# A change to a kernel

A Trainium2 kernel in raw Bass. Each change is traced through the code before it is run; then its result is given, and at the end why.

## The inputs

From the reference program:

~~~python
D_MODEL = 2048
BATCH = 1
SEQ = 256
DEPTH = 1
HEAD_DIM = 64
D_MIX = D_MODEL
N_MIX_HEADS = D_MIX // HEAD_DIM
N_CONV_GROUPS = N_MIX_HEADS // 4
N_FOX_HEADS = (N_MIX_HEADS - N_CONV_GROUPS) // 2
N_NSA_HEADS = N_MIX_HEADS - N_CONV_GROUPS - N_FOX_HEADS
NSA_GROUP = 4
N_NSA_KV = N_NSA_HEADS // NSA_GROUP
D_FOX = N_FOX_HEADS * HEAD_DIM
D_NSA = N_NSA_HEADS * HEAD_DIM
D_NSA_KV = N_NSA_KV * HEAD_DIM
D_CONV = N_CONV_GROUPS * HEAD_DIM
IN_SPLITS = (D_FOX, D_FOX, D_FOX, N_FOX_HEADS,
             D_NSA, D_NSA_KV, D_NSA_KV, D_NSA_KV, D_NSA_KV, D_NSA_KV, D_NSA_KV, 3 * N_NSA_HEADS,
             D_CONV, D_CONV)
D_IN = sum(IN_SPLITS)
D_FF = 4 * D_MODEL
Q_BLOCK = 128
CMP_LEN = 32
CMP_STRIDE = 16
SEL_LEN = 64
N_SEL = 16
WINDOW = 512
CONV_WIDTH = 31
N_BUCKETS = 32
MAX_DISTANCE = 128
EPS = 1e-6
NEG = -1e30
BIG = 1e9
kernel_name = "hybrid_fox_nsa_conformer_adaln_trunk"
_drawn_inputs = setup_inputs
def setup_inputs(seed: int = 0) -> dict:
    key = jax.random.key(seed)
    ks = jax.random.split(key, 24)
    n = jax.random.normal
    f32 = jnp.float32
    L, Dh = CMP_LEN, HEAD_DIM
    return {
        "x": n(ks[0], (BATCH, SEQ, D_MODEL), f32),
        "c": n(ks[1], (BATCH, D_MODEL), f32),
        "w_mod": n(ks[2], (DEPTH, D_MODEL, 6 * D_MODEL), f32) * (0.5 * D_MODEL ** -0.5),
        "b_mod": n(ks[3], (DEPTH, 6 * D_MODEL), f32) * 0.02,
        "norm1_g": 1.0 + 0.05 * n(ks[4], (DEPTH, D_MODEL), f32),
        "w_in": n(ks[5], (DEPTH, D_MODEL, D_IN), f32) * D_MODEL ** -0.5,
        "b_f": jax.random.uniform(ks[6], (DEPTH, N_FOX_HEADS), f32, 3.0, 6.0),
        "w_cmp_k": n(ks[7], (DEPTH, L, Dh, Dh), f32) * (L * Dh) ** -0.5,
        "w_cmp_v": n(ks[8], (DEPTH, L, Dh, Dh), f32) * (L * Dh) ** -0.5,
        "pos_cmp": n(ks[9], (DEPTH, L, Dh), f32) * 0.5,
        "conv_w": n(ks[10], (DEPTH, CONV_WIDTH, D_CONV), f32) * CONV_WIDTH ** -0.5,
        "conv_b": n(ks[11], (DEPTH, D_CONV), f32) * 0.02,
        "conv_ln_g": 1.0 + 0.05 * n(ks[12], (DEPTH, D_CONV), f32),
        "conv_ln_b": n(ks[13], (DEPTH, D_CONV), f32) * 0.02,
        "w_out": n(ks[14], (DEPTH, D_MIX, D_MODEL), f32) * D_MIX ** -0.5,
        "norm2_g": 1.0 + 0.05 * n(ks[15], (DEPTH, D_MODEL), f32),
        "w_mlp1": n(ks[16], (DEPTH, D_MODEL, D_FF), f32) * D_MODEL ** -0.5,
        "w_mlp2": n(ks[17], (DEPTH, D_FF, D_MODEL), f32) * D_FF ** -0.5,
        "rel_bias": n(ks[18], (N_BUCKETS, N_NSA_HEADS), f32) * 0.5,
        "final_g": 1.0 + 0.05 * n(ks[19], (D_MODEL,), f32),
    }
def setup_inputs(seed=0):
    import zlib
    import numpy as np
    out = dict(_drawn_inputs(seed))
    spreads = {}
    factors = {'norm1_g': 6.885,
     'b_f': 4.004,
     'conv_b': 29.718,
     'conv_ln_g': 24.863,
     'conv_ln_b': 62.929,
     'rel_bias': 2.702,
     'norm2_g': 4.973,
     'pos_cmp': 3.029}
    for name, (base, spread) in spreads.items():
        noise = np.random.default_rng([zlib.crc32(name.encode()), seed]).standard_normal(out[name].shape)
        drawn = base * np.exp(spread * noise) if base else spread * noise
        out[name] = __import__('jax').numpy.asarray(drawn.astype(out[name].dtype))
    for name, factor in factors.items():
        out[name] = (out[name] * factor).astype(out[name].dtype)
    return out
~~~

## The kernel

This version passes the check below. Parts that the changes do not touch are left out, as marked.

~~~python
import math
from contextlib import ExitStack
import numpy as np
import concourse.bass as bass
from concourse import mybir
P = 128
D = 2048
S = 256
TT = S // P
KT = D // P
FF = 4 * D
HD = 64
NFOX = 12
NNSA = 12
NKV = 3
NCMP = 15
NCMP0 = 7
CMP_STRIDE = 16
CMP_LEN = 32
CONV_W = 31
CT = 4
D_CONV = CT * P
GW = 512
TAIL = 176
NB = 32
NEG = -1e30
SCALE = 8.0
EPS = 1e-6
QUARTERS = 4
HALVES = 8
N_IN = 11
COL_F = 768
COL_G = COL_F + NFOX
COL_V = COL_G + 3 * NNSA
VCOLS = 2 * GW + TAIL
CA, CG, FV, FE, NQ, NS, NC, FA, FB, FC, TL = range(N_IN)
STRAIGHT = (FV, FE, TL)
UNITS = [(g, 0, 1) for g in range(N_IN)]
UNITS += [(g, q, 1) for q in (1, 2) for g in (FA, FB, FC, TL)]
UNITS += [(g, 1, 3) for g in (CA, CG, FV, FE)]
UNITS += [(g, 3, 1) for g in (FA, FB, FC)]
UNITS += [(g, 1, 3) for g in (NQ, NS, NC)]
UNITS += [(TL, 3, 1)]
N_UNITS = len(UNITS)
OPENED = [g not in (FA, FB, FC, TL) or q in (0, 3) for g, q, _ in UNITS]
CLOSED = [g not in (FA, FB, FC, TL) or q in (2, 3) for g, q, _ in UNITS]
COPIED = [u for u, (g, q, n) in enumerate(UNITS) if CLOSED[u] and q + n < 4]
ADDED = [u for u, (g, q, n) in enumerate(UNITS) if CLOSED[u] and q + n == 4]
IN_QUARTERS = [(g, q) for g, first, n in UNITS for q in range(first, first + n)]
N_IN_Q = len(IN_QUARTERS)
FIRST_HALF = [2 * sum(n for _, _, n in UNITS[:u]) for u in range(N_UNITS + 1)]
HALF_AT = [(u, j) for u, (_, _, n) in enumerate(UNITS) for j in range(2 * n)]
IN_HALVES = 2 * N_IN_Q
assert N_IN_Q == 4 * N_IN
def added(g):
    return 1 + [UNITS[u][0] for u in ADDED].index(g)
G_OUT = N_IN
G_MLP = G_OUT + 4
N_GROUPS = G_MLP + 8 * QUARTERS
BPAD = 384
VECTOR_TAPS = [18, 22, 26]
SCALAR_TAPS = [tap for tap in range(CONV_W) if tap not in VECTOR_TAPS]
SUMS = 4 + 8
TAP_HALF = FIRST_HALF[ADDED[1] + 1] + 6
assert TAP_HALF + CONV_W <= IN_HALVES
MOD_FIRST = 8
MOD_G1 = 2 * KT
MOD_H2 = 3 * KT
MOD_G2 = 5 * KT
MODS_IN = [1 + q % 2 for q in range(10)] + [1] + [1] * 8 + [1, 2, 1, 1, 2, 1] + [0] * 19
assert len(MODS_IN) == N_IN_Q
MOD_IN = sum(MODS_IN)
MOD_LEAD = 2
H_AT = {8: 2, 14: 3, 18: 4, 24: 5, 32: 6, 39: 7}
MOD_HEADS = [a for a in range(36) if a not in (9, 10, 11, 12, 13, 16, 24, 28)]
MOD_OUT = [4, 3, 3, 2]
assert MOD_FIRST + MOD_IN + len(MOD_HEADS) + sum(MOD_OUT) == MOD_G2
def view(ap, dims, shift=0):
    return bass.AP(ap.tensor, ap.offset + shift, [list(ap.ap[0])] + [list(d) for d in dims])
def build(nc, x_d, c_d, crow_d, wmod_d, bcol_d, bmod_d, n1_d, n2_d, fg_d, main_d, tail_d, bf_d, wck_d, wcv_d, pos_d,
          convw_d, convb_d, lng_d, lnb_d, rel_d, onehot_d, out_d):
    f32, f32r = mybir.dt.float32, mybir.dt.float32r
    ALU, ACT, AX = mybir.AluOpType, mybir.ActivationFunctionType, mybir.AxisListType
    bias_scratch = nc.dram_tensor("bias_scratch", (NNSA, BPAD), f32, kind="Internal").ap()
    ctx = ExitStack()
    with ctx:
        def sb(name, shape, dt=f32, where=ctx):
            return where.enter_context(nc.sbuf_tensor(name, shape, dt))
        def sem(name):
            return ctx.enter_context(nc.semaphore(name))
# ... lines 91 to 118 left out
        convw = sb("convw", [P, CT, CONV_W])
        convb = sb("convb", [P, CT])
# ... lines 121 to 126 left out
        act_hi = sb("act_hi", [P, KT, S], f32r, region)
        act_lo = sb("act_lo", [P, KT, S], f32r, region)
# ... lines 129 to 150 left out
        conv_in = sb("conv_in", [P, CT, CONV_W - 1 + S], f32, phase)
        conv_y = sb("conv_y", [P, CT, S], f32, phase)
# ... lines 153 to 182 left out
        conv_p = [mix[:, i, 0:CT * S].rearrange("p (k t) -> p k t", k=CT) for i in range(TT)]
# ... lines 184 to 188 left out
        pair = [ctx.enter_context(nc.psum_tensor(f"pair{i}", [P, 2 * GW], f32)) for i in range(4)]
# ... lines 190 to 201 left out
        evac_act = sem("evac_act")
        evac_dve = sem("evac_dve")
        evac_add = sem("evac_add")
# ... lines 205 to 231 left out
        conv_tap = sem("conv_tap")
        conv_sem = sem("conv_sem")
# ... lines 234 to 270 left out
        N_SMALL = 10
        def block_half(tensor, j, width):
            return tensor[(j // 2) % 4][:, (j % 2) * 2 * width:(j % 2 + 1) * 2 * width]
        def result_of(g, bank):
            by_feature = bank[:, :].rearrange("p (k t) -> p k t", k=4)
            if g == CA:
                return conv_in[:, :, CONV_W - 1:], by_feature
            if g == CG:
                return conv_y[:, :, :], by_feature
            if g in STRAIGHT:
                at, width = {FV: (0, GW), FE: (GW, GW), TL: (2 * GW, TAIL)}[g]
                return val[:, :, at:at + width], bank[:, :].rearrange("p (t n) -> p t n", t=TT)[:, :, 0:width]
            at = 4 * (FA, FB, FC, NQ, NS, NC).index(g)
            return z_t[:, at:at + 4, :], by_feature
        def final_part(i):
            return i // 2, slice(i % 2 * (D // 2), (i % 2 + 1) * (D // 2))
# ... lines 287 to 289 left out
            def weights(g, q):
                sp.wait_ge(lo_done, (g - 1) * 8 + 2 * q + 2)
                sp.dma_start(raw[q][:, :], main_d[g * 4 + q, :, :]).then_inc(raw_full[q], 16)
            def weights_in(n):
                if n < 4:
                    sp.wait_ge(mod_step, MOD_FIRST - 4 + n + 2)
                else:
                    sp.wait_ge(lo_done, 2 * (n - 4) + 2)
                g, q = IN_QUARTERS[n]
                if g == TL:
                    sp.dma_start(raw[n % 4][:, 0:4 * TAIL], tail_d[q, :, :]).then_inc(raw_full[n % 4], 16)
                else:
                    sp.dma_start(raw[n % 4][:, :], main_d[n, :, :]).then_inc(raw_full[n % 4], 16)
            def modulation(m, slot):
                if not (isinstance(m, int) and m < MOD_FIRST + 2):
                    sp.wait_ge(mod_step, m)
                sp.dma_start(mod_raw[slot][:, :], wmod_d[m, :, :]).then_inc(mod_full[slot], 16)
# ... lines 307 to 338 left out
            def mlp_loads(q):
                for i in range(8):
                    for r in range(4):
                        weights(q * 8 + (G_MLP + i), r)
                        if i < 4 and r == 1:
                            modulation(q * 4 + (5 * KT + i), i % 2)
# ... lines 345 to 358 left out
            def step(ins):
                nonlocal n
                ins.then_inc(pool_c, 1)
                n += 1
                pool.wait_ge(pool_c, n)
# ... lines 364 to 389 left out
        def _(act):
            A = nc.scalar.activation
# ... lines 392 to 399 left out
            for dst, src in loads:
                act.dma_start(dst, src).then_inc(small_in, 16)
            assert len(loads) == N_SMALL
            def sqrt_table(n):
                act.wait_ge(c_sig, 1)
                A(table[:, n:n + 1], c_tmp[:, 0:1], ACT.Sqrt)
# ... lines 406 to 415 left out
            for tt in range(TT):
                A(x_a[:, tt, :], x_a[:, tt, :], ACT.Copy, scale=rstd[:, tt:tt + 1]).then_inc(xn_ok, 1)
            for b in range(KT // 2):
                act.wait_ge(xt_ps, b + 1)
                A(xn_t[:, 2 * b:2 * b + 2, :], aux[b % 2][:, :].rearrange("p (k t) -> p k t", k=2),
                  ACT.Copy).then_inc(xt_ok, 1)
            def weight_hi(g, j, width=GW):
                act.wait_ge(raw_full[j // 2], (g + (1 + MOD_FIRST // 4)) * 16)
                if not (isinstance(g, int) and g == 0 and j < 4):
                    act.wait_ge(pe_half, g * 8 + j - 3)
                A(w_hi[j % 4][:, 0:2 * width], block_half(raw, j, width), ACT.Copy).then_inc(hi_done, 1)
            def weight_hi_in(n):
                weight_hi(n // 8, n % 8, TAIL if UNITS[HALF_AT[n][0]][0] == TL else GW)
            def scale_shift(b):
                act.wait_ge(col_ok, b + 1)
                if b >= 2:
                    act.wait_ge(h_ready, b - 1)
                for k in (2 * b, 2 * b + 1):
                    A(h_f[b % 2][:, (k % 2) * S:(k % 2 + 1) * S], xn_t[:, k, :], ACT.Identity,
                      bias=m_sum[:, 2 * k:2 * k + 1], scale=scale_h[:, k:k + 1]).then_inc(h_ok, 1)
                act.wait_ge(h_ok, 2 * b + 2)
                A(act_hi[:, 2 * b:2 * b + 2, :], h_f[b % 2][:, :].rearrange("p (k t) -> p k t", k=2), ACT.Copy)\
                    .then_inc(h_hi, 1)
            def bias_rows():
                act.wait_ge(consts, 1)
                act.wait_ge(bias_ps, 1)
                A(bias_p[:, P - 1:P - 1 + S], aux[3][0:NNSA, 0:S], ACT.Copy, scale=SCALE).then_inc(bias_row, 1)
                act.wait_ge(bias_row, 1)
                act.dma_start(bias_scratch[:, :], bias_p[:, :]).then_inc(bias_out, 16)
            def copy_result(u):
                act.wait_ge(pe_half, FIRST_HALF[u + 1])
                dst, src = result_of(UNITS[u][0], pair[u % 4])
                A(dst, src, ACT.Copy).then_inc(evac_act, 1)
            for b in range(2):
                scale_shift(b)
                weight_hi_in(b)
            for n in range(2, IN_HALVES):
                if n == 4:
                    bias_rows()
                for u in COPIED:
                    if n == FIRST_HALF[u + 1] + 3:
                        if u == COPIED[0]:
                            act.wait_ge(bias_out, 16)
                        copy_result(u)
                if n == TAP_HALF - 1:
                    act.wait_ge(evac_add, added(CG))
                    A(conv_y[:, :, :], conv_y[:, :, :], ACT.Sigmoid).then_inc(conv_sig, 1)
                tap = n - TAP_HALF - 1
                if tap in SCALAR_TAPS:
                    i = SCALAR_TAPS.index(tap)
                    act.wait_ge(conv_sem, SCALAR_TAPS[i - 2] + 1 if i > 2 else 1)
                    for ct in range(CT):
                        dst = conv_y[:, ct, :] if tap == 0 else conv_p[i % 2][:, ct, :]
                        last = A(dst, conv_in[:, ct, tap:tap + S], ACT.Copy if tap else ACT.Identity,
                                 scale=convw[:, ct, tap:tap + 1], bias=0.0 if tap else convb[:, ct:ct + 1])
                    last.then_inc(conv_tap, 1)
                if n in H_AT:
                    scale_shift(H_AT[n])
                weight_hi_in(n)
                if n == IN_HALVES - 4:
                    act.wait_ge(evac_add, added(FE))
                    A(gate[:, :, :], val[:, :, COL_G:COL_G + 3 * NNSA], ACT.Sigmoid).then_inc(gate_ok, 1)
                    act.wait_ge(lf_in, 1)
                    A(lf[1][:, :, :], lf[1][:, :, :], ACT.Exp, scale=-1.0).then_inc(lf_exp, 1)
            act.wait_ge(pe_half, 8 * N_IN)
            act.wait_ge(bias_out, 16)
            diag = bass.AP(bias_scratch.tensor, bias_scratch.offset, [[1, P], [BPAD, NNSA], [1, S]])
# ... lines 483 to 486 left out
            def conv_norm(part):
                if part == 0:
                    act.wait_ge(ln_var, 1)
                    A(root_b, var_b, ACT.Sqrt).then_inc(ln_root, 1)
                else:
                    act.wait_ge(ln_y, 1)
                    A(conv_in[:, :, 0:S], conv_y[:, :, :], ACT.Sigmoid).then_inc(ln_sig, 1)
            def attend(a):
                if a < 36:
                    act.wait_ge(s_biased, a + 1)
                    A(score[a % 3][:, 0:P], score[a % 3][:, 0:P], ACT.Exp, scale=-1.0,
                      bias=neg_max[:, 2 * a:2 * a + 1], accum_out=row_sum[:, 2 * a:2 * a + 1])
                    A(score[a % 3][:, P:3 * P], score[a % 3][:, P:3 * P], ACT.Exp, scale=-1.0,
                      bias=neg_max[:, 2 * a + 1:2 * a + 2], accum_out=row_sum[:, 2 * a + 1:2 * a + 2])\
                        .then_inc(p_ready, 1)
                b = a - 2
                if 0 <= b < 36:
                    act.wait_ge(t_ready, b + 1)
                    if b >= 2:
                        act.wait_ge(o_ready, b - 1)
                    A(prob_t[b % 2][:, :], t_bank[b % 2][:, 0:3 * P], ACT.Copy).then_inc(t_act, 1)
            for a in range(36 + 2):
                attend(a)
                if a >= 36:
                    for j in range(2):
                        weight_hi(G_OUT, 2 * (a - 36) + j)
                if a == 4:
                    act.wait_ge(evac_add, added(NC))
                    A(k_swap[HD:P, :, :], z_t[0:HD, 18:21, :], ACT.Copy).then_inc(swap_ok, 1)
                    A(k_swap[0:HD, :, :], z_t[HD:P, 18:21, :], ACT.Copy).then_inc(swap_ok, 1)
                if a == 7:
                    conv_norm(0)
                if a == 13:
                    conv_norm(1)
                if a == 26:
                    act.wait_ge(cmp_x, 3)
                    A(p_cmp[:, :, :, 0:16], s_cmp[:, :, :, :], ACT.Exp, scale=1.0 / SCALE).then_inc(cmp_exp, 1)
            for b in range(8):
                if b < 6:
                    act.wait_ge(mt_ps, b + 1)
                    A(act_hi[:, 2 * b:2 * b + 2, :], aux[b % 2][:, :].rearrange("p (k t) -> p k t", k=2),
                      ACT.Copy).then_inc(mt_hi, 1)
                else:
                    if b == 6:
                        act.wait_ge(mt_ps, 6)
                    A(act_hi[:, 2 * b:2 * b + 2, :], conv_y[:, 2 * (b - 6):2 * (b - 6) + 2, :],
                      ACT.Copy).then_inc(mt_hi, 1)
            def squares(n, cg, sums, junk):
                act.wait_ge(x2_sum, sums)
                for tt in range(TT):
                    A(junk[tt][:, cg * GW:(cg + 1) * GW], x2[:, tt, cg * GW:(cg + 1) * GW], ACT.Square,
                      accum_out=ssq[:, n, tt, cg:cg + 1]).then_inc(act_sq, 1)
            junk = [xn2[:, tt, :] for tt in range(TT)]
            for i in range(4):
                for j in range(HALVES):
                    if j == 7 and i:
                        squares(1, i - 1, i, junk)
                    if j == 4 and i == 1:
                        act.wait_ge(pe_mod, 1)
                        for cg in range(4):
                            A(acc[1][:, cg * GW:(cg + 1) * GW], aux[cg][:, :], ACT.Copy).then_inc(gate_row, 1)
                    if i or j >= 4:
                        weight_hi(G_OUT + i, j)
# ... lines 550 to 556 left out
            for b in range(KT // 2):
# ... lines 558 to 560 left out
                for k in (2 * b, 2 * b + 1):
                    A(h2_f[b % 2][:, (k % 2) * S:(k % 2 + 1) * S], aux[b % 2][:, (k % 2) * S:(k % 2 + 1) * S],
                      ACT.Identity, bias=m_sum[:, 2 * KT + 2 * k:2 * KT + 2 * k + 1],
                      scale=scale_h[:, k:k + 1]).then_inc(h_ok, 1)
            def mlp_quarter(q, first=False, final=False):
                for i in range(8):
                    g = q * 8 + (G_MLP + i)
                    for j in range(HALVES):
                        if j == 4 and 1 <= i <= 4:
                            act.wait_ge(pe_half, g * 8)
                            if not (first and i == 1):
                                act.wait_ge(u_ready, q * 4 + (i - 1))
                            A(relu[:, :], pair[i % 2][:, :], ACT.Relu).then_inc(evac_act, 1)
                        if j == 7 and final and i >= 5:
                            squares(2, i - 5, SUMS - 4 + (i - 4), mod_raw)
# ... lines 576 to 592 left out
            for i in (1, 3):
                tt, cols = final_part(i)
                A(y_out[i][:, 0:D // 2], y[:, tt, cols], ACT.Copy, scale=rstd[:, tt:tt + 1]).then_inc(y_ok_act, 1)
        @block.tensor
        def _(pe):
            mm = nc.tensor.matmul
            def feature_rows(par, j, k, kk, begin, end):
                for m in range(4):
                    out = pair[par][:, m * S:(m + 1) * S]
                    cols = slice(kk * GW + m * P, kk * GW + (m + 1) * P)
                    hi, lo = w_hi[j % 4][:, cols], w_lo[j % 4][:, cols]
                    mm(out, hi, act_hi[:, k, :], start=begin and m % 2 == 0, stop=False, skip_group_check=True)
                    mm(out, hi, act_lo[:, k, :], start=False, stop=False, skip_group_check=True)
                    last = mm(out, lo, act_hi[:, k, :], start=False, stop=end, skip_group_check=True)
                return last
            def token_rows(par, j, k, kk, a_hi, a_lo, begin, end, width=GW):
                for tt in range(TT):
                    out = pair[par][:, tt * GW:tt * GW + width]
                    cols = slice(kk * width, (kk + 1) * width)
                    hi, lo = w_hi[j % 4][:, cols], w_lo[j % 4][:, cols]
                    t_hi, t_lo = a_hi[:, k, tt * P:(tt + 1) * P], a_lo[:, k, tt * P:(tt + 1) * P]
                    mm(out, t_hi, hi, start=begin, stop=False)
                    mm(out, t_hi, lo, start=False, stop=False)
                    last = mm(out, t_lo, hi, start=False, stop=end)
                return last
            def transposed_group(g, par, ready, reach):
                for j in range(HALVES):
                    pe.wait_ge(ready, reach(j))
                    pe.wait_ge(lo_done, g * 8 + (j + 1))
                    for kk in range(2):
                        k = 2 * j + kk
                        last = feature_rows(par, j, k, kk, k == 0, k == KT - 1)
                    last.then_inc(pe_half, 1)
            def straight_group(g, par, a_hi, a_lo, ready, reach):
                for j in range(HALVES):
                    pe.wait_ge(ready, reach(j))
                    pe.wait_ge(lo_done, g * 8 + (j + 1))
                    for kk in range(2):
                        k = 2 * j + kk
                        last = token_rows(par, j, k, kk, a_hi, a_lo, k == 0, k == KT - 1)
                    last.then_inc(pe_half, 1)
            def half_in(n):
                u, j = HALF_AT[n]
                g, q0, nq = UNITS[u]
                if j == 0 and u >= 4 and OPENED[u]:
                    if u - 4 in COPIED:
                        pe.wait_ge(evac_act, COPIED.index(u - 4) + 1)
                    else:
                        pe.wait_ge(evac_add, ADDED.index(u - 4) + 1)
                pe.wait_ge(h_ready, 2 * q0 + j + 1)
                pe.wait_ge(lo_done, n + 1)
                for kk in range(2):
                    k = 4 * q0 + 2 * j + kk
                    begin = OPENED[u] and j == kk == 0
                    end = CLOSED[u] and j == 2 * nq - 1 and kk == 1
                    if g in STRAIGHT:
                        last = token_rows(u % 4, n, k, kk, act_hi, act_lo, begin, end, TAIL if g == TL else GW)
                    else:
                        last = feature_rows(u % 4, n, k, kk, begin, end)
                last.then_inc(pe_half, 1)
            def rows(a, banks):
                for cg in range(4):
                    last = mm(banks[cg], ones[:, :], acc[a][:, cg * GW:(cg + 1) * GW], start=True, stop=True)
                last.then_inc(pe_mod, 1)
            pe.wait_ge(consts, 1)
# ... lines 658 to 667 left out
            for n in range(IN_HALVES):
                if n == 2:
                    pe.wait_ge(small_in, 16 * N_SMALL)
                    mm(aux[3][0:NNSA, 0:S], rel_t[:, :], onehot[:, :], start=True, stop=True).then_inc(bias_ps, 1)
                if n == FIRST_HALF[2]:
                    pe.wait_ge(xt_ok, KT // 2)
# ... lines 674 to 676 left out
            pe.wait_ge(lf_ok, 1)
            pe.wait_ge(evac_add, added(NS))
            for n, base in enumerate((0, HD)):
                out = aux[1 + n][base:base + NFOX, 0:S]
# ... lines 681 to 685 left out
            def key_of(a, base):
                if a < NFOX:
                    return z_t[base:base + HD, 6 + a // 2, :]
                n = (a - NFOX) // NNSA * NKV + (a - NFOX) % NNSA // 4
                if n % 2 == a % 2:
                    return z_t[base:base + HD, 18 + n // 2, :]
                return k_swap[base:base + HD, n // 2, :]
# ... lines 693 to 709 left out
            def transposes(a):
                pe.wait_ge(p_ready, a + 1)
                if a == 0:
                    pe.wait_ge(evac_add, N_IN)
                if a >= 2:
                    pe.wait_ge(t_act, a - 1)
                for n in range(3):
                    last = nc.tensor.transpose(t_bank[a % 2][:, n * P:(n + 1) * P],
                                               score[a % 3][:, n * P:(n + 1) * P], ident[:, :])
                last.then_inc(t_ready, 1)
            def outputs(a):
                pe.wait_ge(t_act, a + 1)
                unit, r = a // 4, a % 4
                if r == 0 and unit >= 2:
                    pe.wait_ge(o_used, unit - 1)
                at = a * HD if a < NFOX else COL_V + ((a - NFOX) // NNSA * NKV + (a - NFOX) % NNSA // 4) * HD
                out = [o_bank[unit % 2][:, (tt * 4 + r) * HD:(tt * 4 + r + 1) * HD] for tt in range(TT)]
                pt = prob_t[a % 2]
                mm(out[0], pt[:, 0:P], val[:, 0, at:at + HD], start=True, stop=True)
                mm(out[1], pt[:, P:2 * P], val[:, 0, at:at + HD], start=True, stop=False)
                mm(out[1], pt[:, 2 * P:3 * P], val[:, 1, at:at + HD], start=False, stop=True).then_inc(o_ready, 1)
            for a in range(36 + 3):
                if a == 2:
                    pe.wait_ge(conv_sem, CONV_W)
                    for ct in range(CT):
                        last = mm(aux[3][:, 0:S], ones_conv[:, :], conv_y[:, ct, :], start=ct == 0,
                                  stop=ct == CT - 1)
                    last.then_inc(ln_ps, 1)
                if a == 5:
                    pe.wait_ge(ln_sq, 1)
                    for ct in range(CT):
                        last = mm(aux[3][:, S:2 * S], ones_conv[:, :], conv_in[:, ct, 0:S], start=ct == 0,
                                  stop=ct == CT - 1)
                    last.then_inc(ln_ps, 1)
                if a == 14:
# ... lines 745 to 821 left out
            def mlp_up(q):
                with pe.Fori(0, 2) as i:
                    for par in range(2):
                        pe.wait_ge(evac_dve, q * 4 + (3 + par))
                        pe.wait_ge(evac_act, q * 4 + i * 2 + (N_IN - 1 + par))
                        transposed_group(q * 8 + i * 2 + (G_MLP + par), (1 + par) % 2, h2_ready, lambda j: j + 1)
            def mlp_down(q, i, par):
                pe.wait_ge(evac_act, q * 4 + (N_IN + 3 + par))
                pe.wait_ge(evac_dve, q * 4 + i + 3)
                straight_group(q * 8 + i + (G_MLP + 4), (1 + par) % 2, u_hi, u_lo, u_ready,
                               lambda j: q * 4 + (j // 2 + 1))
# ... lines 833 to 843 left out
        def _(dve):
# ... lines 845 to 847 left out
            def link(ins):
                ins.then_inc(dve_c, 1)
                chain[0] += 1
                dve.wait_ge(dve_c, chain[0])
            def weight_lo(g, j, width=GW):
                dve.wait_ge(hi_done, g * 8 + (j + 1))
                TTn(w_lo[j % 4][:, 0:2 * width], block_half(raw, j, width),
                    w_hi[j % 4][:, 0:2 * width].bitcast(f32), ALU.subtract).then_inc(lo_done, 1)
            def modulation_column(m, src, full, arrivals):
                dve.wait_ge(full, arrivals)
                col = m if m < MOD_G1 else m - KT
                v.tensor_tensor_reduce(out=src[:, :], in0=src[:, :], in1=acc[0][:, :], scale=1.0, scalar=0.0,
                                       op0=ALU.mult, op1=ALU.add, accum_out=m_col[:, col:col + 1])\
                    .then_inc(mod_step, 1)
            def modulation_row(m, k, gate, src, full, arrivals, first=False):
                dve.wait_ge(full, arrivals)
                if first:
                    dve.wait_ge(acc_init[gate], 16)
                dve.wait_ge(mod_step, m + 1)
                out = acc[1 - gate][:, :]
                STT(out, src[:, :], c_act[:, bass.ds(k, 1)], out, ALU.mult, ALU.add).then_inc(mod_step, 1)
            def later_modulation(m):
                n = m - MOD_FIRST
                source = (mod_raw[n % 2], mod_full[n % 2], 16 * (n // 2 + 1))
                if MOD_G1 <= m < MOD_H2:
                    modulation_row(m, m - MOD_G1, 0, *source, first=m == MOD_G1)
                else:
                    modulation_column(m, *source)
            def scale_shift(first, count, done, gain, at):
                dve.wait_ge(mod_step, done + 1)
                cols = slice(2 * first, 2 * (first + count))
                link(TTn(m_sum[:, cols], m_col[:, cols], b_col[:, cols], ALU.add))
                STT(scale_h[:, at:at + count], view(m_sum[:, cols], [[2, count]], 1), 1.0, gain[:, at:at + count],
                    ALU.add, ALU.mult).then_inc(col_ok, 1)
            def inverse_rms(n):
                dve.wait_ge(act_sq, 4 * TT * (n + 1))
                link(v.tensor_reduce(newton[:, :], ssq[:, n, :, :], AX.X, ALU.add))
                TS(mean_sq[:, :], newton[:, :], 1.0 / D, EPS, ALU.mult, ALU.add).then_inc(dve_ms, 1)
                dve.wait_ge(act_root, n + 1)
                link(v.reciprocal(rstd[:, :], root[:, :]))
                link(TTn(newton[:, :], rstd[:, :], rstd[:, :], ALU.mult))
                link(TTn(newton[:, :], newton[:, :], mean_sq[:, :], ALU.mult))
                link(TS(newton[:, :], newton[:, :], -0.5, 1.5, ALU.mult, ALU.add))
                TTn(rstd[:, :], rstd[:, :], newton[:, :], ALU.mult).then_inc(rstd_ok, 1)
# ... lines 892 to 895 left out
            def split_h(b):
                dve.wait_ge(h_hi, b + 1)
                src = h_f[b % 2][:, :].rearrange("p (k t) -> p k t", k=2)
                TTn(act_lo[:, 2 * b:2 * b + 2, :], src, act_hi[:, 2 * b:2 * b + 2, :].bitcast(f32),
                    ALU.subtract).then_inc(h_ready, 1)
            def weight_lo_in(n):
                weight_lo(n // 8, n % 8, TAIL if UNITS[HALF_AT[n][0]][0] == TL else GW)
# ... lines 903 to 908 left out
            def split_h2(b):
                dve.wait_ge(h_ok, KT + 2 * b + 2)
                src = h2_f[b % 2][:, :].rearrange("p (k t) -> p k t", k=2)
                v.tensor_copy(act_hi[:, 2 * b:2 * b + 2, :], src).then_inc(h_hi, 1)
                dve.wait_ge(h_hi, KT // 2 + b + 1)
                TTn(act_lo[:, 2 * b:2 * b + 2, :], src, act_hi[:, 2 * b:2 * b + 2, :].bitcast(f32),
                    ALU.subtract).then_inc(h2_ready, 1)
            def add_tap(tap):
                if tap < 0:
                    dve.wait_ge(conv_sig, 1)
                    TTn(conv_in[:, :, CONV_W - 1:], conv_in[:, :, CONV_W - 1:], conv_y[:, :, :], ALU.mult)\
                        .then_inc(conv_sem, 1)
                elif tap in VECTOR_TAPS:
                    dve.wait_ge(conv_sem, tap)
                    for ct in range(CT):
                        last = STT(conv_y[:, ct, :], conv_in[:, ct, tap:tap + S], convw[:, ct, tap:tap + 1],
                                   conv_y[:, ct, :], ALU.mult, ALU.add)
                    last.then_inc(conv_sem, 1)
                elif tap > 0:
                    n = SCALAR_TAPS.index(tap)
                    dve.wait_ge(conv_tap, n + 1)
                    dve.wait_ge(conv_sem, tap)
                    TTn(conv_y[:, :, :], conv_y[:, :, :], conv_p[n % 2], ALU.add).then_inc(conv_sem, 1)
            def add_result(u):
                dve.wait_ge(pe_half, FIRST_HALF[u + 1])
                dve.wait_ge(evac_act, 1 + [UNITS[c][0] for c in COPIED].index(UNITS[u][0]))
                dst, src = result_of(UNITS[u][0], pair[u % 4])
                TTn(dst, dst, src, ALU.add).then_inc(evac_add, 1)
            m = MOD_FIRST
            for n in range(IN_HALVES):
                if n < 2:
                    split_h(n)
                if n == 8:
                    dve.wait_ge(bias_out, 16)
                    link(v.memset(conv_in[:, :, 0:CONV_W - 1], 0.0))
                for u in ADDED:
                    if n == FIRST_HALF[u + 1] + 3:
                        add_result(u)
                if n == TAP_HALF:
                    add_tap(-1)
                weight_lo_in(n)
                if n - TAP_HALF - 1 > 0:
                    add_tap(n - TAP_HALF - 1)
                if n - 1 in H_AT:
                    split_h(H_AT[n - 1])
                if n % 2:
                    for _ in range(MODS_IN[n // 2]):
                        later_modulation(m)
# ... lines 957 to 959 left out
                if n == IN_HALVES - 6:
                    dve.wait_ge(small_in, 16 * N_SMALL)
                    dve.wait_ge(evac_add, added(FE))
                    link(TTn(lf[0][:, :, :], val[:, :, COL_F:COL_F + NFOX],
                             view(bf_b[:, :], [[0, TT], [1, NFOX]]), ALU.add))
                    STT(lf[1][:, :, :], lf[0][:, :, :], -1.0, lf[0][:, :, :], ALU.mult, ALU.max).then_inc(lf_in, 1)
                if n == IN_HALVES - 2:
                    e, r, r2, s = (lf[i][:, :, :] for i in (1, 2, 3, 4))
# ... lines 968 to 991 left out
            def bias_of(h, tt):
                n = (tt + 1) * P
                return view(bias_t[:, h, :], [[-1, n]], n - 1)
            def cmp_bias(tt, count):
                at = S - 1 - (CMP_LEN - 1) if tt else P - 1 - (CMP_LEN - 1)
                return view(bias_t[:, :, :], [[S, NNSA], [-CMP_STRIDE, count]], at)
            def compress_inputs(n):
                dve.wait_ge(evac_add, added(NC))
                dst, tokens, blocks = ((0, 0, 16), (1, 16, 15))[n]
                for odd in range(2):
                    src = z_t[odd * HD:(odd + 1) * HD, 21:24, :]
                    pos = view(pos_t[odd * HD:(odd + 1) * HD, :], [[0, 3], [0, blocks], [1, 16]], 16 * dst)
                    out = view(cmp_in[dst * HD:(dst + 1) * HD, odd:odd + 1, :],
                               [[2 * S, 3], [16, blocks], [1, 16]])
                    last = TTn(out, view(src, [[S, 3], [16, blocks], [1, 16]], tokens), pos, ALU.add)
                last.then_inc(cmp_x, 1)
            def outputs(unit):
                a = 4 * unit
                dve.wait_ge(o_ready, a + 4)
# ... lines 1011 to 1025 left out
                else:
                    t = view(add_t[:, :], [[4 * HD, TT], [HD, 4], [1, HD]])
                    TTn(t, bank, r, ALU.mult).then_inc(o_used, 1)
                    dve.wait_ge(o_used, unit + 1)
                    link(TTn(out, out, t, ALU.add))
            for a in range(36 + 5):
# ... lines 1032 to 1048 left out
                        weight_lo(G_OUT, j)
                if a >= 5 and (a - 5) % 4 == 3:
                    outputs((a - 5) // 4)
                if a in MOD_HEADS:
                    later_modulation(m)
                    m += 1
                if a == 2:
                    dve.wait_ge(ln_ps, 1)
                    link(TTn(conv_y[:, :, :], conv_y[:, :, :], view(aux[3][:, 0:S], [[0, CT], [1, S]]),
                             ALU.subtract))
                    TTn(conv_in[:, :, 0:S], conv_y[:, :, :], conv_y[:, :, :], ALU.mult).then_inc(ln_sq, 1)
                if a in (12, 13):
                    dve.wait_ge(pe_half, 8 * N_IN)
                    compress_inputs(a - 12)
                if a == 6:
                    dve.wait_ge(ln_ps, 2)
                    TS(var_b, aux[3][:, S:2 * S], EPS, None, ALU.add).then_inc(ln_var, 1)
                if a == 9:
                    dve.wait_ge(ln_root, 1)
                    link(v.reciprocal(inv_b, root_b))
                    link(TTn(newton_b, inv_b, inv_b, ALU.mult))
                    link(TTn(newton_b, newton_b, var_b, ALU.mult))
                    link(TS(newton_b, newton_b, -0.5, 1.5, ALU.mult, ALU.add))
                    link(TTn(inv_b, inv_b, newton_b, ALU.mult))
                if a == 10:
                    link(TTn(conv_y[:, :, :], conv_y[:, :, :], view(conv_in[:, 2, 0:S], [[0, CT], [1, S]]),
                             ALU.mult))
                if a == 11:
                    for ct in range(CT):
                        last = TS(conv_y[:, ct, :], conv_y[:, ct, :], lng[:, ct:ct + 1], lnb[:, ct:ct + 1],
                                  ALU.mult, ALU.add)
                    last.then_inc(ln_y, 1)
                if a == 16:
                    dve.wait_ge(ln_sig, 1)
                    link(TTn(conv_y[:, :, :], conv_y[:, :, :], conv_in[:, :, 0:S], ALU.mult))
                if a == 15:
                    v.memset(v_cmp[:, :, :], 0.0)
                    v.memset(k_cmp[:, :, :], 0.0)
                    link(v.memset(v_cmp_t[:, :, :], 0.0))
# ... lines 1088 to 1147 left out
            def gated(bank3, row, cols, done):
                gate3 = view(row[:, cols], [[0, TT], [1, GW]])
                if done:
                    dve.wait_ge(x2_sum, done)
                TTn(upd3, bank3, gate3, ALU.mult).then_inc(evac_dve, 1)
            upd3 = upd[:, :].rearrange("p (t n) -> p t n", t=TT)
            bank3 = [pair[i][:, :].rearrange("p (t n) -> p t n", t=TT) for i in range(2)]
            def out_residual(i):
                dve.wait_ge(pe_half, 8 * (G_OUT + i + 1))
                if i == 0:
                    dve.wait_ge(x2_in, 16 * TT)
                    dve.wait_ge(gate_row, 4)
                cols = slice(i * GW, (i + 1) * GW)
                gated(bank3[(1 + i) % 2], acc[1], cols, i)
                dve.wait_ge(evac_dve, i + 1)
                TTn(x2[:, :, cols], x2[:, :, cols], upd3, ALU.add).then_inc(x2_sum, 1)
# ... lines 1164 to 1185 left out
            def square(q, i):
                tiles = slice(4 * i, 4 * i + 4)
                r3 = relu[:, :].rearrange("p (k t) -> p k t", k=4)
                dve.wait_ge(evac_act, q * 4 + (N_IN + i + 1))
                TTn(relu[:, :], relu[:, :], relu[:, :], ALU.mult).then_inc(u_step, 1)
                dve.wait_ge(u_step, q * 8 + (2 * i + 1))
                v.tensor_copy(u_hi[:, tiles, :], r3).then_inc(u_step, 1)
                dve.wait_ge(u_step, q * 8 + (2 * i + 2))
                TTn(u_lo[:, tiles, :], r3, u_hi[:, tiles, :].bitcast(f32), ALU.subtract).then_inc(u_ready, 1)
            def down_sum(q, cg, first=False):
                cols = slice(cg * GW, (cg + 1) * GW)
                dve.wait_ge(pe_half, q * 64 + 8 * (G_MLP + 4 + cg + 1))
                if first:
                    v.tensor_copy(y[:, :, cols], bank3[(1 + cg) % 2]).then_inc(evac_dve, 1)
                else:
                    dve.wait_ge(evac_dve, q * 4 + (cg + 1))
                    TTn(y[:, :, cols], y[:, :, cols], bank3[(1 + cg) % 2], ALU.add).then_inc(evac_dve, 1)
            def gate_y():
                dve.wait_ge(gate_row, 8)
                dve.wait_ge(evac_dve, 4 + 4 * (QUARTERS - 1))
                for cg in range(4):
                    cols = slice(cg * GW, (cg + 1) * GW)
                    link(TTn(y[:, :, cols], y[:, :, cols], view(acc[0][:, cols], [[0, TT], [1, GW]]), ALU.mult))
                    TTn(x2[:, :, cols], x2[:, :, cols], y[:, :, cols], ALU.add).then_inc(x2_sum, 1)
                    yield
            def down_last(cg):
                cols = slice(cg * GW, (cg + 1) * GW)
                done = 4 * QUARTERS + cg + 1
                dve.wait_ge(pe_half, 8 * (N_GROUPS - 4 + cg + 1))
                gated(bank3[(1 + cg) % 2], acc[0], cols, 8 + cg)
                dve.wait_ge(evac_dve, done)
                TTn(x2[:, :, cols], x2[:, :, cols], upd3, ALU.add).then_inc(x2_sum, 1)
                dve.wait_ge(x2_sum, 8 + cg + 1)
                TTn(y[:, :, cols], x2[:, :, cols], view(acc[1][:, cols], [[0, TT], [1, GW]]), ALU.mult)\
                    .then_inc(y_gain, 1)
# ... lines 1221 to 1253 left out
def t5_one_hot():
    n = np.arange(S)
    exact = NB // 2
    nf = np.maximum(n, 1).astype(np.float32)
    large = exact + (np.log(nf / np.float32(exact)) / np.float32(math.log(128 / exact))
                     * np.float32(NB - exact)).astype(np.int32)
    bucket = np.where(n < exact, n, np.minimum(large, NB - 1))
    return np.ascontiguousarray((np.arange(NB)[:, None] == bucket[None, :]).astype(np.float32))
def blocks(w):
    n = w.shape[1] // GW
    return w.reshape(4, 4, P, n, GW).transpose(3, 0, 2, 1, 4).reshape(n * 4, P, 4 * GW)
def by_partition(a, tiles):
    return np.ascontiguousarray(np.asarray(a).reshape(tiles, P).T)
def kernel(x, c, w_mod, b_mod, norm1_g, w_in, b_f, w_cmp_k, w_cmp_v, pos_cmp, conv_w, conv_b, conv_ln_g,
# ... lines 1268 to 1274 left out
    def by_column(shift, scale):
        w = mod[:, [shift, scale]].reshape(D, 2, KT, P).transpose(2, 1, 3, 0).reshape(2 * KT, P, D)
        return w, b_mod6[[shift, scale]].reshape(2, KT, P).transpose(2, 1, 0).reshape(P, 2 * KT)
# ... lines 1278 to 1282 left out
    at = dict(zip(names, np.split(w_in, np.cumsum(sizes)[:-1], axis=1)))
# ... lines 1284 to 1319 left out
    for name, a in host.items():
        a = np.ascontiguousarray(a)
        arrays[f"in_{name}"] = a
        args.append(nc.dram_tensor(f"in_{name}", a.shape, mybir.dt.from_np(a.dtype), kind="ExternalInput").ap())
    out = nc.dram_tensor("out", (S, D), mybir.dt.float32, kind="ExternalOutput").ap()
# ... lines 1325 to 1331 left out
~~~

## The check

Each version is built for the chip and then run in the instruction-level simulator with its race detector on. The run must end, and the outputs must be finite and agree with the reference within bounds. A version can fail by a data race, a semaphore race, a deadlock, NaN or inf, wrong values, a read of memory that it has not written, or a refusal by the build. The simulator fills memory that was never written with NaN and refuses most reads of bytes that still belong to an earlier tile.

## Change 1, to the kernel above

~~~diff
--- before.py
+++ after.py
@@ -35,21 +35,24 @@
 VCOLS = 2 * GW + TAIL
 CA, CG, FV, FE, NQ, NS, NC, FA, FB, FC, TL = range(N_IN)
 STRAIGHT = (FV, FE, TL)
-UNITS = [(g, 0, 1) for g in range(N_IN)]
-UNITS += [(g, q, 1) for q in (1, 2) for g in (FA, FB, FC, TL)]
-UNITS += [(g, 1, 3) for g in (CA, CG, FV, FE)]
-UNITS += [(g, 3, 1) for g in (FA, FB, FC)]
-UNITS += [(g, 1, 3) for g in (NQ, NS, NC)]
-UNITS += [(TL, 3, 1)]
+OPEN_LONG = {FA: 3, FB: 0, FC: 1, TL: 2}
+OPEN_LATE = {CA: 3, CG: 0, FV: 1, FE: 2}
+UNITS = [(g, 0, 1, g % 4, True, g not in OPEN_LONG) for g in range(N_IN)]
+UNITS += [(g, q, 1, OPEN_LONG[g], False, q == 2) for q in (1, 2) for g in OPEN_LONG]
+UNITS += [(g, q, 1, OPEN_LATE[g], q == 1, q == 3)
+          for g, q in ((CA, 1), (CG, 1), (CA, 2), (CG, 2), (FV, 1), (FE, 1),
+                       (CA, 3), (CG, 3), (FV, 2), (FE, 2), (FV, 3), (FE, 3))]
+UNITS += [(g, 3, 1, i, True, True) for g, i in ((FA, 3), (FB, 0), (FC, 1))]
+UNITS += [(g, 1, 3, i, True, True) for g, i in ((NQ, 2), (NS, 3), (NC, 0))]
+UNITS += [(TL, 3, 1, 1, True, True)]
 N_UNITS = len(UNITS)
-OPENED = [g not in (FA, FB, FC, TL) or q in (0, 3) for g, q, _ in UNITS]
-CLOSED = [g not in (FA, FB, FC, TL) or q in (2, 3) for g, q, _ in UNITS]
-COPIED = [u for u, (g, q, n) in enumerate(UNITS) if CLOSED[u] and q + n < 4]
-ADDED = [u for u, (g, q, n) in enumerate(UNITS) if CLOSED[u] and q + n == 4]
-IN_QUARTERS = [(g, q) for g, first, n in UNITS for q in range(first, first + n)]
+COPIED = [u for u, (g, q, n, _, _, closed) in enumerate(UNITS) if closed and q + n < 4]
+ADDED = [u for u, (g, q, n, _, _, closed) in enumerate(UNITS) if closed and q + n == 4]
+BEFORE = [max((w for w in range(u) if UNITS[w][3] == UNITS[u][3]), default=None) for u in range(N_UNITS)]
+IN_QUARTERS = [(g, q) for g, first, n, *_ in UNITS for q in range(first, first + n)]
 N_IN_Q = len(IN_QUARTERS)
-FIRST_HALF = [2 * sum(n for _, _, n in UNITS[:u]) for u in range(N_UNITS + 1)]
-HALF_AT = [(u, j) for u, (_, _, n) in enumerate(UNITS) for j in range(2 * n)]
+FIRST_HALF = [2 * sum(unit[2] for unit in UNITS[:u]) for u in range(N_UNITS + 1)]
+HALF_AT = [(u, j) for u, unit in enumerate(UNITS) for j in range(2 * unit[2])]
 IN_HALVES = 2 * N_IN_Q
 assert N_IN_Q == 4 * N_IN
 def added(g):
@@ -62,17 +65,17 @@
 SCALAR_TAPS = [tap for tap in range(CONV_W) if tap not in VECTOR_TAPS]
 SUMS = 4 + 8
 TAP_HALF = FIRST_HALF[ADDED[1] + 1] + 6
-assert TAP_HALF + CONV_W <= IN_HALVES
+TAPS_IN = IN_HALVES - TAP_HALF - 1
 MOD_FIRST = 8
 MOD_G1 = 2 * KT
 MOD_H2 = 3 * KT
 MOD_G2 = 5 * KT
-MODS_IN = [1 + q % 2 for q in range(10)] + [1] + [1] * 8 + [1, 2, 1, 1, 2, 1] + [0] * 19
+MODS_IN = [1 + (q in (3, 8)) for q in range(14)] + [0] + [1] * 15 + [0] * 14
 assert len(MODS_IN) == N_IN_Q
 MOD_IN = sum(MODS_IN)
 MOD_LEAD = 2
-H_AT = {8: 2, 14: 3, 18: 4, 24: 5, 32: 6, 39: 7}
-MOD_HEADS = [a for a in range(36) if a not in (9, 10, 11, 12, 13, 16, 24, 28)]
+H_AT = {10: 2, 16: 3, 23: 4, 30: 5, 38: 6, 46: 7}
+MOD_HEADS = [a for a in range(36) if a not in (13, 14, 15, 16, 17, 20, 24)]
 MOD_OUT = [4, 3, 3, 2]
 assert MOD_FIRST + MOD_IN + len(MOD_HEADS) + sum(MOD_OUT) == MOD_G2
 def view(ap, dims, shift=0):
@@ -444,13 +447,22 @@
                 act.dma_start(bias_scratch[:, :], bias_p[:, :]).then_inc(bias_out, 16)
             def copy_result(u):
                 act.wait_ge(pe_half, FIRST_HALF[u + 1])
-                dst, src = result_of(UNITS[u][0], pair[u % 4])
+                dst, src = result_of(UNITS[u][0], pair[UNITS[u][3]])
                 A(dst, src, ACT.Copy).then_inc(evac_act, 1)
+            def conv_products(tap):
+                if tap in SCALAR_TAPS:
+                    i = SCALAR_TAPS.index(tap)
+                    act.wait_ge(conv_sem, SCALAR_TAPS[i - 2] + 1 if i > 2 else 1)
+                    for ct in range(CT):
+                        dst = conv_y[:, ct, :] if tap == 0 else conv_p[i % 2][:, ct, :]
+                        last = A(dst, conv_in[:, ct, tap:tap + S], ACT.Copy if tap else ACT.Identity,
+                                 scale=convw[:, ct, tap:tap + 1], bias=0.0 if tap else convb[:, ct:ct + 1])
+                    last.then_inc(conv_tap, 1)
             for b in range(2):
                 scale_shift(b)
                 weight_hi_in(b)
             for n in range(2, IN_HALVES):
-                if n == 4:
+                if n == 5:
                     bias_rows()
                 for u in COPIED:
                     if n == FIRST_HALF[u + 1] + 3:
@@ -460,15 +472,7 @@
                 if n == TAP_HALF - 1:
                     act.wait_ge(evac_add, added(CG))
                     A(conv_y[:, :, :], conv_y[:, :, :], ACT.Sigmoid).then_inc(conv_sig, 1)
-                tap = n - TAP_HALF - 1
-                if tap in SCALAR_TAPS:
-                    i = SCALAR_TAPS.index(tap)
-                    act.wait_ge(conv_sem, SCALAR_TAPS[i - 2] + 1 if i > 2 else 1)
-                    for ct in range(CT):
-                        dst = conv_y[:, ct, :] if tap == 0 else conv_p[i % 2][:, ct, :]
-                        last = A(dst, conv_in[:, ct, tap:tap + S], ACT.Copy if tap else ACT.Identity,
-                                 scale=convw[:, ct, tap:tap + 1], bias=0.0 if tap else convb[:, ct:ct + 1])
-                    last.then_inc(conv_tap, 1)
+                conv_products(n - TAP_HALF - 1)
                 if n in H_AT:
                     scale_shift(H_AT[n])
                 weight_hi_in(n)
@@ -506,6 +510,7 @@
                         act.wait_ge(o_ready, b - 1)
                     A(prob_t[b % 2][:, :], t_bank[b % 2][:, 0:3 * P], ACT.Copy).then_inc(t_act, 1)
             for a in range(36 + 2):
+                conv_products(TAPS_IN + a)
                 attend(a)
                 if a >= 36:
                     for j in range(2):
@@ -514,9 +519,9 @@
                     act.wait_ge(evac_add, added(NC))
                     A(k_swap[HD:P, :, :], z_t[0:HD, 18:21, :], ACT.Copy).then_inc(swap_ok, 1)
                     A(k_swap[0:HD, :, :], z_t[HD:P, 18:21, :], ACT.Copy).then_inc(swap_ok, 1)
-                if a == 7:
+                if a == 11:
                     conv_norm(0)
-                if a == 13:
+                if a == 17:
                     conv_norm(1)
                 if a == 26:
                     act.wait_ge(cmp_x, 3)
@@ -633,22 +638,22 @@
                     last.then_inc(pe_half, 1)
             def half_in(n):
                 u, j = HALF_AT[n]
-                g, q0, nq = UNITS[u]
-                if j == 0 and u >= 4 and OPENED[u]:
-                    if u - 4 in COPIED:
-                        pe.wait_ge(evac_act, COPIED.index(u - 4) + 1)
+                g, q0, nq, at, opened, closed = UNITS[u]
+                if j == 0 and opened and BEFORE[u] is not None:
+                    if BEFORE[u] in COPIED:
+                        pe.wait_ge(evac_act, COPIED.index(BEFORE[u]) + 1)
                     else:
-                        pe.wait_ge(evac_add, ADDED.index(u - 4) + 1)
+                        pe.wait_ge(evac_add, ADDED.index(BEFORE[u]) + 1)
                 pe.wait_ge(h_ready, 2 * q0 + j + 1)
                 pe.wait_ge(lo_done, n + 1)
                 for kk in range(2):
                     k = 4 * q0 + 2 * j + kk
-                    begin = OPENED[u] and j == kk == 0
-                    end = CLOSED[u] and j == 2 * nq - 1 and kk == 1
+                    begin = opened and j == kk == 0
+                    end = closed and j == 2 * nq - 1 and kk == 1
                     if g in STRAIGHT:
-                        last = token_rows(u % 4, n, k, kk, act_hi, act_lo, begin, end, TAIL if g == TL else GW)
+                        last = token_rows(at, n, k, kk, act_hi, act_lo, begin, end, TAIL if g == TL else GW)
                     else:
-                        last = feature_rows(u % 4, n, k, kk, begin, end)
+                        last = feature_rows(at, n, k, kk, begin, end)
                 last.then_inc(pe_half, 1)
             def rows(a, banks):
                 for cg in range(4):
@@ -729,13 +734,13 @@
                 mm(out[1], pt[:, P:2 * P], val[:, 0, at:at + HD], start=True, stop=False)
                 mm(out[1], pt[:, 2 * P:3 * P], val[:, 1, at:at + HD], start=False, stop=True).then_inc(o_ready, 1)
             for a in range(36 + 3):
-                if a == 2:
+                if a == 6:
                     pe.wait_ge(conv_sem, CONV_W)
                     for ct in range(CT):
                         last = mm(aux[3][:, 0:S], ones_conv[:, :], conv_y[:, ct, :], start=ct == 0,
                                   stop=ct == CT - 1)
                     last.then_inc(ln_ps, 1)
-                if a == 5:
+                if a == 9:
                     pe.wait_ge(ln_sq, 1)
                     for ct in range(CT):
                         last = mm(aux[3][:, S:2 * S], ones_conv[:, :], conv_in[:, ct, 0:S], start=ct == 0,
@@ -932,7 +937,7 @@
             def add_result(u):
                 dve.wait_ge(pe_half, FIRST_HALF[u + 1])
                 dve.wait_ge(evac_act, 1 + [UNITS[c][0] for c in COPIED].index(UNITS[u][0]))
-                dst, src = result_of(UNITS[u][0], pair[u % 4])
+                dst, src = result_of(UNITS[u][0], pair[UNITS[u][3]])
                 TTn(dst, dst, src, ALU.add).then_inc(evac_add, 1)
             m = MOD_FIRST
             for n in range(IN_HALVES):
@@ -947,7 +952,7 @@
                 if n == TAP_HALF:
                     add_tap(-1)
                 weight_lo_in(n)
-                if n - TAP_HALF - 1 > 0:
+                if 0 < n - TAP_HALF - 1 < CONV_W:
                     add_tap(n - TAP_HALF - 1)
                 if n - 1 in H_AT:
                     split_h(H_AT[n - 1])
@@ -1052,7 +1057,9 @@
                 if a in MOD_HEADS:
                     later_modulation(m)
                     m += 1
-                if a == 2:
+                if 0 < TAPS_IN + a < CONV_W:
+                    add_tap(TAPS_IN + a)
+                if a == 6:
                     dve.wait_ge(ln_ps, 1)
                     link(TTn(conv_y[:, :, :], conv_y[:, :, :], view(aux[3][:, 0:S], [[0, CT], [1, S]]),
                              ALU.subtract))
@@ -1060,25 +1067,25 @@
                 if a in (12, 13):
                     dve.wait_ge(pe_half, 8 * N_IN)
                     compress_inputs(a - 12)
-                if a == 6:
+                if a == 10:
                     dve.wait_ge(ln_ps, 2)
                     TS(var_b, aux[3][:, S:2 * S], EPS, None, ALU.add).then_inc(ln_var, 1)
-                if a == 9:
+                if a == 13:
                     dve.wait_ge(ln_root, 1)
                     link(v.reciprocal(inv_b, root_b))
                     link(TTn(newton_b, inv_b, inv_b, ALU.mult))
                     link(TTn(newton_b, newton_b, var_b, ALU.mult))
                     link(TS(newton_b, newton_b, -0.5, 1.5, ALU.mult, ALU.add))
                     link(TTn(inv_b, inv_b, newton_b, ALU.mult))
-                if a == 10:
+                if a == 14:
                     link(TTn(conv_y[:, :, :], conv_y[:, :, :], view(conv_in[:, 2, 0:S], [[0, CT], [1, S]]),
                              ALU.mult))
-                if a == 11:
+                if a == 15:
                     for ct in range(CT):
                         last = TS(conv_y[:, ct, :], conv_y[:, ct, :], lng[:, ct:ct + 1], lnb[:, ct:ct + 1],
                                   ALU.mult, ALU.add)
                     last.then_inc(ln_y, 1)
-                if a == 16:
+                if a == 20:
                     dve.wait_ge(ln_sig, 1)
                     link(TTn(conv_y[:, :, :], conv_y[:, :, :], conv_in[:, :, 0:S], ALU.mult))
                 if a == 15:
~~~

### Trace

1. The diff in order.
- `UNITS` becomes six-tuples (group, quarter, count, pair, opened, closed). CA, CG, FV and FE are split into single quarters. `COPIED`, `ADDED`, `BEFORE`, `FIRST_HALF` and `HALF_AT` derive from it.
- `TAPS_IN` replaces the assert. `MODS_IN`, `H_AT` and `MOD_HEADS` change.
- ACT: `copy_result` takes the listed pair, `conv_products` is a function called in both loops, `bias_rows` moves to n=5, and `conv_norm` moves to a=11 and 17.
- PE: `half_in` waits on `BEFORE[u]`. The LN matmuls into `aux[3]` move to a=6 and 9.
- DVE: `add_result` takes the listed pair, the taps spill into the head loop, and the norm steps move four iterations later.

2. Unit table by hand. u0–10 are the first quarters on pair g%4. u11–14 and u15–18 are FA, FB, FC, TL on pairs 3, 0, 1, 2. u19–30 are CA1, CG1, CA2, CG2, FV1, FE1, CA3, CG3, FV2, FE2, FV3, FE3 on pairs 3, 0, 3, 0, 1, 2, 3, 0, 1, 2, 1, 2. u31–33 are FA, FB, FC on 3, 0, 1. u34–36 are NQ, NS, NC on 2, 3, 0, and u37 is TL on 1. The quarter count is 11+8+12+3+9+1=44, so the assert holds.

3. Counts. `COPIED`=[0..6,15..18] has 11 entries. `ADDED`=[25,26,29..37] has 11, in the order CA, CG, FV, FE, FA, FB, FC, NQ, NS, NC, TL. Both group orders equal the old ones, so later constants such as `N_IN - 1 + par` keep their meaning.

4. Does another group touch an open accumulator? Pair 3 carries u7, u11, u15 (FA), then u19, u21, u25 (CA). Pair 0 carries u8, u12, u16, then u20, u22, u26. Pair 1 carries u9, u13, u17, then u23, u27, u29. Pair 2 carries u10, u14, u18, then u24, u28, u30. No foreign start falls between an open and its close. The Trainium skill's PSUM page says a first matmul clears `has_written` for its own bank and quadrants only, so interleaving across pairs keeps the sums. In `feature_rows`, m=0 and m=2 start the two banks once each.

5. Is each bank evacuated before it reopens? u4 (half 8) waits for the copy of u0, issued at n=5. u10 (half 20) waits for u6, at n=17. u19 (half 38) waits `evac_act` 8, the copy of u15 at n=35. u20, u23, u24 (halves 40, 46, 48) wait for copies at n=37, 39, 41. u31 (half 62) waits `evac_add` 1, at DVE n=55. u32 at 64 needs the add at 57; u33 at 66 needs 63; u34 at 68 needs 65; u35 at 74 needs 67; u36 at 80 needs 69; u37 at 86 needs 71. Every producer precedes its consumer in the lockstep, and `BEFORE` names the true previous user.

6. Activation tiles. Half 22 needs `h_ready` 3; tile pair 2 splits at DVE n=11. Half 23 needs 4, split at 17. Half 30 needs 5, split at 24. Half 31 needs 6: `H_AT[30]=5`, split at DVE n=31 after `weight_lo_in(31)`. Does DVE need PE half 31 first? `weight_hi` for 31 waits only `pe_half` 28, so no cycle. Halves 50 and 51 need 7 and 8, split at 39 and 47.

7. Modulation supply. The new `MODS_IN` has 44 entries with sum 31, and `MOD_HEADS` has 29: 8+31+29+12=80, so the assert holds. Tile pair b needs 4(b+1) columns. m reaches 12 by n=7 (13), 16 by n=15 (17), 20 by n=19, 24 by n=27, 28 at n=37 and 32 at n=45. These precede ACT n=10, 16, 23, 30, 38 and 46. The lines issuing the DVE `scale_shift` are left out. Margins for b=6 and 7 are exact if it fires at multiples of four; the old table gives b=7 column 32 at n=37 against H at 39, which agrees with that reading.

8. `bias_rows` at n=5. `COPIED[0]` also fires at n=5, but `bias_rows` comes first in the body, so `act.wait_ge(bias_out, 16)` meets a DMA already issued. If `aux[3]` shares pair 3, that pair first opens at half 6, whose weights need `weight_hi_in(6)`, issued after ACT's `bias_row` wait. That reuse is ordered.

9. Taps. `TAP_HALF`=54+6=60 and `TAPS_IN`=27. Sigmoid at n=59 waits `evac_add` 2, produced at DVE n=57. The in-loop trips give taps 0–26; a=0..3 give 27–30, and larger arguments are rejected on both engines. `conv_sem` ends at 1+30=31, which PE awaits at a=6.

10. ACT waits in the spill. Tap 27 has index 24 and waits `SCALAR_TAPS[22] + 1`=25. Tap 28 waits 26, tap 29 waits 28 and tap 30 waits 29. Each value frees the same `conv_p[i % 2]`. DVE tap 27 (a=0) waits `conv_tap` 25, which ACT posts before `attend(0)`.

11. Could the spill lock? DVE a=1 needs ACT's product 28, behind `attend(0)` and so `s_biased` 1. The line posting `s_biased` is left out. It would have to come as late as DVE a=2 to close a cycle. For tap 30, ACT is behind `attend(2)`, which needs `t_ready` 1 from PE's `transposes(0)`, and PE blocks for the convolution only at a=6. No printed line forms a cycle.

12. Do attention outputs overwrite `conv_p` in `mix`? `outputs(0)` first runs at a=8, while the last tap add is DVE a=3, and between them DVE waits for `ln_ps` at a=6, which PE posts only after its own `conv_sem` wait. ACT's last product is awaited through `conv_tap`.

13. Norm chain. PE a=6 posts `ln_ps` 1; DVE a=6 subtracts and posts `ln_sq`; PE a=9; DVE a=10 posts `ln_var`; ACT a=11; DVE a=13, 14, 15; ACT a=17; DVE a=20. Each stage is later than its producer and every wait moved with it. The norm chain last reads `aux[3]` at DVE a=10. The PE work at a=14 is left out, but `compress_inputs` on DVE at a=12 and 13 follows that read. `conv_y` is next read by ACT in the `mt_hi` copies, far later.

14. Other readers: `gate` at n=84 needs `evac_add` 4, posted at n=65, and `lf` at n=82 needs the same. The final pairs of NQ, NS, NC and TL stay 2, 3, 0 and 1, so PE's `added(NS)` wait before using `aux[1]` and `aux[2]` still covers them. Weight slots go by half number n, independent of pair, and the loader indexes by `IN_QUARTERS`.

15. Weighing: no printed line leaves an access unordered or a count short. The riskiest new access is the spilled product writing `conv_p` inside the head loop, closed by `act.wait_ge(conv_sem, SCALAR_TAPS[i - 2] + 1 if i > 2 else 1)`. The remaining doubt is left-out code tied to the modulation schedule and `s_biased`. The forecast is a pass.

Verdict before the run: it passes the check (chance of passing: 85 in 100).

### Result

The version passed the check. It also gave the right result on a Trainium2 chip.

## Why change 1 passed

A near version deadlocked:

~~~text
DeadlockException: Deadlock detected!
simulate(): machine quiescent with 42 timeline(s) still parked — deadlock:
  core 0 I-2764: parked on SemWait { wait: SyncWait { sync_type: semaphore, id: 111, ant_name: Some("lo_done"), wait_mode: sem_ge_imm, wait_value: Some(6), wait_reg: None }, receive_overhead_ns: 29 }
  core 0 I-7562: parked on SemWait { wait: SyncWait { sync_type: semaphore, id: 110, ant_name: Some("hi_done"), wait_mode: sem_ge_imm, wait_value: Some(6), wait_reg: None }, receive_overhead_ns: 7 }
~~~

From that version to this one:

~~~diff
--- before.py
+++ after.py
@@ -463,5 +463,5 @@
                 weight_hi_in(b)
             for n in range(2, IN_HALVES):
-                if n == 6:
+                if n == 5:
                     bias_rows()
                 for u in COPIED:
~~~

The tightest place is the start of ACT's input loop. `copy_result` for `COPIED[0]` is due at `n == FIRST_HALF[u + 1] + 3`, which is 2 + 3 = 5, and it is preceded by `act.wait_ge(bias_out, 16)`. Only the DMA inside `bias_rows()` raises `bias_out`, and ACT itself issues that DMA. With `if n == 5:` the call stands earlier in the same trip, so the wait meets a DMA already issued.

The near version has `if n == 6:`. ACT then stops in trip 5 on `bias_out`, one trip before it would issue the DMA. It has run `weight_hi_in` for halves 0 to 4, so `hi_done` is 5. DVE in `weight_lo` for half 5 waits for `hi_done` 6, and PE for half 5 waits for `lo_done` 6. The message prints exactly those two waits. ACT's own parked wait is not among the two printed lines, but the counts put it there. The rule comes from the code: an engine cannot pass a wait whose only increment it issues later.

For the rest, `BEFORE[u]` makes every reopened pair wait for its true last user, and the spilled taps keep their `conv_sem` and `conv_tap` counts.

The trace in hindsight. The forecast was right. Step 8 holds the deciding check: it places `bias_rows` before the `bias_out` wait in trip 5, which is what the near version breaks. Steps 3 to 5 (11 copies, 11 adds, each pair evacuated before reopening) and steps 9 and 10 (taps 27 to 30 at a=0 to 3, waits 25, 26, 28, 29) recount correctly. No count in the trace is false, but the bound in step 11 is too loose: a first `s_biased` post placed after `add_tap` in DVE trip a=1 would already close the cycle, not only one in a=2. Step 7 rested on the left-out DVE `scale_shift` calls, step 11 on the left-out line that posts `s_biased`, and steps 8, 12, 13 and 14 partly on left-out buffer definitions or PE and DVE lines. The pass settles the doubts of steps 7 and 11 against a deadlock in this version. Step 15 ranked the spilled `conv_p` write as riskiest, while the near version failed at the point closed in step 8.

To carry over. When a change moves a call that issues a DMA within one engine's unrolled loop, compute the trip of the first wait on that DMA's semaphore in the same engine's stream, and check that the call comes earlier, in statement order too if both fall in one trip.
